# A change to a kernel

A Trainium2 kernel in Tile. Each change is traced through the code before it is run; then its result is given, and at the end why.

## The inputs

From the reference program:

~~~python
D_MODEL = 1024
BATCH = 1
SEQ = 1024
DEPTH = 2
HEAD_DIM = 64
A_WIDTH = D_MODEL // 2
A_HEADS = A_WIDTH // HEAD_DIM
CHUNK = 128
B_WIDTH = D_MODEL // 2
CONV_WIDTH = 31
IN_WIDTH = 2 * A_WIDTH + 2 * B_WIDTH
ATTN_HEADS = D_MODEL // HEAD_DIM
DILATED_PATTERNS = ((128, 1), (512, 4), (2048, 16))
BLOCK = 128
ROPE_THETA = 10000.0
D_FF = 2816
FFN_CONV_WIDTH = 3
EPS = 1e-6
NEG = -1e30
kernel_name = 'hybrid_gmlp_conformer_dilated_attn_block'
_drawn_inputs = setup_inputs
def setup_inputs(seed: int = 0) -> dict:
    key = jax.random.key(seed)
    keys = iter(jax.random.split(key, 32))
    n_even = (DEPTH + 1) // 2
    n_odd = DEPTH // 2
    f32 = jnp.float32
    def nrm(shape, scale):
        return jax.random.normal(next(keys), shape, f32) * scale
    def gain(shape):
        return 1.0 + nrm(shape, 0.02)
    return {
        'x': nrm((BATCH, SEQ, D_MODEL), 1.0),
        'even_norm_g': gain((n_even, D_MODEL)),
        'even_w_in': nrm((n_even, D_MODEL, IN_WIDTH), D_MODEL ** -0.5),
        'even_b_in': nrm((n_even, IN_WIDTH), 0.02),
        'even_v_ln_g': gain((n_even, A_WIDTH)),
        'even_v_ln_b': nrm((n_even, A_WIDTH), 0.02),
        'even_w_s': nrm((n_even, A_HEADS, CHUNK, CHUNK), CHUNK ** -0.5),
        'even_b_s': gain((n_even, A_HEADS, CHUNK)),
        'even_conv_w': nrm((n_even, CONV_WIDTH, B_WIDTH), CONV_WIDTH ** -0.5),
        'even_conv_b': nrm((n_even, B_WIDTH), 0.02),
        'even_conv_ln_g': gain((n_even, B_WIDTH)),
        'even_conv_ln_b': nrm((n_even, B_WIDTH), 0.02),
        'even_w_out': nrm((n_even, A_WIDTH + B_WIDTH, D_MODEL), (A_WIDTH + B_WIDTH) ** -0.5),
        'odd_norm_g': gain((n_odd, D_MODEL)),
        'odd_w_qkv': nrm((n_odd, D_MODEL, 3 * D_MODEL), D_MODEL ** -0.5),
        'odd_w_o': nrm((n_odd, D_MODEL, D_MODEL), D_MODEL ** -0.5),
        'ffn_norm_g': gain((DEPTH, D_MODEL)),
        'ffn_w_up': nrm((DEPTH, D_MODEL, 2 * D_FF), D_MODEL ** -0.5),
        'ffn_conv_w': nrm((DEPTH, FFN_CONV_WIDTH, 2 * D_FF), FFN_CONV_WIDTH ** -0.5),
        'ffn_conv_b': nrm((DEPTH, 2 * D_FF), 0.02),
        'ffn_w_down': nrm((DEPTH, D_FF, D_MODEL), D_FF ** -0.5),
        'final_norm_g': gain((D_MODEL,)),
    }
def setup_inputs(seed=0):
    import zlib
    import numpy as np
    out = dict(_drawn_inputs(seed))
    spreads = {}
    factors = {'even_norm_g': 3.247,
     'even_b_in': 3.333,
     'even_v_ln_g': 8.0,
     'even_v_ln_b': 8.0,
     'even_b_s': 6.438,
     'even_conv_b': 3.103,
     'even_conv_ln_g': 5.223,
     'even_conv_ln_b': 6.072,
     'odd_norm_g': 8.0,
     'ffn_norm_g': 3.229,
     'ffn_conv_b': 3.214,
     'final_norm_g': 2.74}
    for name, (base, spread) in spreads.items():
        noise = np.random.default_rng([zlib.crc32(name.encode()), seed]).standard_normal(out[name].shape)
        drawn = base * np.exp(spread * noise) if base else spread * noise
        out[name] = jnp.asarray(drawn.astype(out[name].dtype))
    for name, factor in factors.items():
        out[name] = (out[name] * factor).astype(out[name].dtype)
    return out
~~~

## The kernel

This version passes the check below. Parts that the changes do not touch are left out, as marked.

~~~python
from collections import deque
from contextlib import ExitStack
import numpy as np
import concourse.bass as bass
import concourse.tile as tile
from concourse import mybir
from concourse.masks import make_identity
from concourse._compat import with_exitstack
F32 = mybir.dt.float32
F32R = mybir.dt.float32r
AF = mybir.ActivationFunctionType
ALU = mybir.AluOpType
P = 128
D = 1024
S = 1024
NT = S // P
KT = D // P
HALF = 512
# ... lines 19 to 22 left out
CONV_W = 31
HD = 64
D_FF = 2816
NPAIR = D_FF // P
EPS = 1e-6
NEG = -1e30
# ... lines 29 to 35 stand in the diff
PAD = NP2
DMA_PAIRS = (8, 8, 8, 8)
DMA_PACE = 3
CLOSE_AT = 6
MERGE_STEPS = 6
MERGE_FROM = 32
# ... lines 42 to 47 left out
NORM_MORE = {"ffn0": (0,) * NT, "attn": (0, 0, 0, -1, 0, 1, 2, 2), "ffn1": (2,) * 7 + (4,)}
# ... lines 49 to 52 left out
W_OUT_AT = (1, 4, 5, 6)
# ... lines 54 to 63 left out
W_IN_AT = (8, 14)
# ... lines 65 to 71 left out
NKP = NPAIR // 2
# ... lines 73 to 78 left out
OPEN_AT = ((1, ("square", 0, 0)), (1, ("high", 1, 0)), (1, ("low", 1, 0)), (2, ("square", 0, 1)),
           (2, ("add", 0, 1)), (3, ("high", 1, 1)), (3, ("low", 1, 1)), (4, ("square", 0, 2)),
           (4, ("add", 0, 2)), (5, ("high", 1, 2)), (5, ("low", 1, 2)), (5, ("square", 0, 3)),
           (5, ("add", 0, 3)), (6, ("high", 1, 3)), (6, ("low", 1, 3)), (8, ("square", 1, 0)),
           (8, ("square", 1, 1)), (9, ("square", 1, 2)), (10, ("square", 1, 3)),
           (12, ("add", 1, 1)), (13, ("add", 1, 2)), (13, ("add", 1, 3)))
# ... lines 85 to 90 stand in the diff
class Ticker:
    def __init__(self):
        self.t = 0
        self.due = {}
        self.hooks = []
    def after(self, n, fn, late=0):
        self.due.setdefault(self.t + n, []).append((late, len(self.due), fn))
    def tick(self, n=1):
        for _ in range(n):
            self.t += 1
            for _, _, fn in sorted(self.due.pop(self.t, []), key=lambda e: e[0]):
# ... lines 102 to 104 left out
    def until(self, cond):
        guard = 0
        while not cond():
# ... lines 108 to 110 left out
    def drain(self):
        while self.due:
            self.tick()
class Meter:
# ... lines 115 to 117 left out
    def __getattr__(self, name):
        fn = getattr(self.eng, name)
        def call(*args, **kw):
            dst = kw["out"] if "out" in kw else args[name == "bn_stats"]
            n = 1
            for d in dst.shape[1:]:
# ... lines 124 to 131 left out
def block_kernel(ctx, tc, io, out):
# ... lines 133 to 138 left out
    after, tick = tk.after, tk.tick
    cpool = ctx.enter_context(tc.tile_pool(name="cpool", bufs=1))
    smpool = ctx.enter_context(tc.tile_pool(name="smpool", bufs=6))
    hpool = ctx.enter_context(tc.tile_pool(name="hpool", bufs=H_TILES))
# ... lines 143 to 145 left out
    dpool = ctx.enter_context(
        tc.tile_pool(name="dpool", bufs=1, space=bass.MemoryType.DRAM))
    uid = [0]
    def nm(base):
        uid[0] += 1
        return f"{base}_{uid[0]}"
    def stile(shape=(P, D), dt=F32, name="s"):
        return spool.tile(list(shape), dt, tag="s", name=nm(name))
    def bank(name="ps"):
        return pspool.tile([P, HALF], F32, tag="ps", name=nm(name))
    def htile(shape=(P, 2, D), dt=F32R, name="h"):
        return hpool.tile(list(shape), dt, tag="h", name=nm(name))
# ... lines 158 to 163 left out
    ident = cpool.tile([P, P], F32, tag="ident", name="ident")
    make_identity(nc, ident)
    mhalf = cpool.tile([P, 4], F32, tag="mhalf", name="mhalf")
    nc.gpsimd.memset(mhalf, -0.5)
    def param(key, shape, l=None):
        t = cpool.tile(list(shape), F32, tag=key, name=nm(key))
        nc.sync.dma_start(t, io[key] if l is None else io[key][l])
        return t
    def f32v(ap):
        return ap.bitcast(F32)
    def hi_of(hi, src):
        nc.scalar.copy(hi, src)
    def lo_of(lo, src, hi, eng=None):
        (eng or vec).tensor_tensor(lo, src, f32v(hi), op=ALU.subtract)
    def split(src, hi, lo, eng=None):
        hi_of(hi, src)
        lo_of(lo, src, hi, eng)
    class Weights:
        def __init__(self, groups):
            self.items = [s for g in groups for s in g]
            self.sizes = [len(g) for g in groups]
            self.gi = 0
            self.nf = 0
            self.raws = deque()
            self.parts = deque()
            self.lo_eng = None
            self.lo_at = 1
        def fetch(self):
            if self.nf < len(self.items):
# ... lines 193 to 195 left out
                self.raws.append(raw)
        def split_next(self, now=False):
            if not self.raws:
                self.fetch()
            if not self.raws:
                return
            raw = self.raws.popleft()
            hi, lo = hpair([P, D], "w")
            hi_of(hi, raw)
            def low():
                lo_of(lo, raw, hi, self.lo_eng)
                self.fetch()
            if now:
                low()
            else:
                after(self.lo_at, low)
            self.parts.append((hi, lo))
        def take(self, spread, delay=0, at=None):
            n = self.sizes[self.gi]
            self.gi += 1
# ... lines 216 to 222 stand in the diff
            return ws
    def mm3(out_ap, st, mv, first, last):
        nc.tensor.matmul(out_ap, st[0], mv[0], start=first, stop=False)
        nc.tensor.matmul(out_ap, st[0], mv[1], start=False, stop=False)
        nc.tensor.matmul(out_ap, st[1], mv[0], start=False, stop=last)
    def col(i):
        return slice(i, i + 1)
# ... lines 230 to 243 left out
    def load_gain(row):
        gb = stile(name="gb")
        nc.sync.dma_start(gb, io["norm_g"][row:row + 1, :].partition_broadcast(P))
# ... lines 247 to 249 left out
    class Normed:
        def __init__(self, raw=False):
            self.blocks = {}
            self.done = [0, 0]
# ... lines 254 to 258 left out
        def at(self, t):
            def pick(k, cs=slice(0, HALF)):
                hi, lo = self.block(t, k // 4)
                return hi[:, k % 4, cs], lo[:, k % 4, cs]
            return pick
        def wait(self, t):
            tk.until(lambda: self.done[t] == 4)
            return self.at(t)
    def rms_start(x_t):
# ... lines 268 to 270 left out
        def mean():
            vec.tensor_scalar(sm[:, 1:2], sm[:, 0:1], 1.0 / D, EPS,
# ... lines 273 to 284 left out
    def norm_tile(i, x_t, gb, hT, on_pool, more=0, at=None):
# ... lines 286 to 294 left out
        def d():
            st["ps"] = []
            for b in range(2):
                ps = bank("psn")
                for k in range(4):
                    ks = slice((4 * b + k) * P, (4 * b + k + 1) * P)
                    nc.tensor.transpose(ps[:, k * P:(k + 1) * P], st["xn"][:, ks], ident)
                st["ps"].append(ps)
        def e():
            c0 = (i % 4) * P
            src = st["ps"]
            if hT.raw is not None:
                hT.raw[i] = r = stile([P, 2, HALF], name="xr")
                for b, ps in enumerate(src):
                    nc.scalar.copy(r[:, b, :], ps)
                src = [r[:, b, :] for b in range(2)]
            for b, ps in enumerate(src):
                hh, hl = hT.block(i // 4, b)
                v = ps.rearrange("p (k t) -> p k t", k=4)
                split(v, hh[:, :, c0:c0 + P], hl[:, :, c0:c0 + P])
            hT.done[i // 4] += 1
        if at is not None:
            for (n, late), fn in zip(at, (a, lambda: st["mean"](), lambda: st["root"](), scale, d, e)):
# ... lines 318 to 324 left out
    class Opening:
        G, MS, Y0, T, R = 0, 8, 16, 24, 32
        def __init__(self):
            self.raw, self.squares, self.hT = {}, {}, Normed()
            self.sm = smpool.tile([P, P], F32, tag="lrow", name="stat", bufs=1)
            nc.sync.dma_start(self.sm[:, 0:KT], io["norm_gT"])
            self.scales, self.ready, self.parts = None, set(), set()
        def fetch(self, t, q):
            self.raw[(t, q)] = r = stile([P, 2, HALF], name="xT")
            src = io["xT"][2 * q:2 * q + 2, :, t * HALF:(t + 1) * HALF]
            nc.sync.dma_start(r, src.rearrange("k p c -> p k c"))
        def high(self, t, q):
            for z in range(2):
                k = 2 * q + z
                hh, _ = self.hT.block(t, k // 4)
                nc.scalar.activation(hh[:, k % 4, :], self.raw[(t, q)][:, z, :], AF.Copy,
                                     scale=self.sm[:, k:k + 1])
        def low(self, t, q):
            for z in range(2):
                k = 2 * q + z
                hh, hl = self.hT.block(t, k // 4)
                vec.scalar_tensor_tensor(hl[:, k % 4, :], self.raw[(t, q)][:, z, :],
                                         self.sm[:, k:k + 1], f32v(hh[:, k % 4, :]),
                                         op0=ALU.mult, op1=ALU.subtract)
            self.parts.add((t, q))
# ... lines 350 to 358 left out
        def stat(self, t):
            sm, c0 = self.sm, 4 * t
            st = {}
            def of(a):
                return slice(a + c0, a + c0 + 4)
            def a():
                st["ps"] = bank("pstat")
                ssq = self.squares.pop((t, 0))
                for i in range(4):
                    nc.tensor.transpose(st["ps"][:, i * P:(i + 1) * P],
                                        ssq[:, 0, i * P:(i + 1) * P], ident)
            def b():
                vec.reduce_sum(sm[:, of(self.MS)], st["ps"].rearrange("p (i c) -> p i c", i=4),
                               axis=mybir.AxisListType.X)
                vec.tensor_scalar(sm[:, of(self.MS)], sm[:, of(self.MS)], 1.0 / D, EPS,
# ... lines 374 to 377 left out
            def d():
                for i in range(4):
                    one = sm[:, self.R + c0 + i:self.R + c0 + i + 1]
                    nc.tensor.transpose(st["ps"][:, i * P:(i + 1) * P],
                                        one.to_broadcast([P, P]), ident)
            def e():
                if self.scales is None:
# ... lines 385 to 394 left out
        def units(self, ws, outs, done):
            for t in range(2):
                x = self.hT.at(t)
                for q in range(4):
                    tk.until(lambda: (t, q) in self.parts)
                    for n, (wh, wl) in enumerate(ws):
                        whv = wh.rearrange("p (k c) -> p k c", k=KT)
                        wlv = wl.rearrange("p (k c) -> p k c", k=KT)
                        if q == 0:
                            outs[(n, t)] = bank("psu")
                        for k in (2 * q, 2 * q + 1):
                            mm3(outs[(n, t)], (whv[:, k, :], wlv[:, k, :]), x(k),
                                k == 0, k == KT - 1)
                        yield
                self.hT.done[t] = 4
                for n in range(2):
                    after(1, lambda n=n, t=t: done(n, t))
    def up_units(hT, ws, outs, done=None):
        for t in range(2):
            x = hT.wait(t)
            for n, (wh, wl) in enumerate(ws):
                whv = wh.rearrange("p (k c) -> p k c", k=KT)
                wlv = wl.rearrange("p (k c) -> p k c", k=KT)
                ps = bank("psu")
                outs[(n, t)] = ps
                for k in range(KT):
                    mm3(ps, (whv[:, k, :], wlv[:, k, :]), x(k), k == 0, k == KT - 1)
                    if k == KT - 1 and done is not None:
                        after(1, lambda n=n, t=t: done(n, t))
                    if k % 2 == 1:
                        yield
    def drive(gen):
        for _ in gen:
            tick()
    def down_units(acts, ws, xs, then=None, to=None, tiles=range(NT), head=0):
        to = to or xs
        n = len(ws)
        units = [(i, t) for i in tiles for t in range(2)]
        banks = {}
        def part(u, js):
            i, t = u
            sl = slice(t * HALF, (t + 1) * HALF)
            for j in js:
                ah, al = acts[j]
                a = ah(i), al(i)
                if j == 0:
                    banks[u] = bank("psd")
                mm3(banks[u], a, (ws[j][0][:, sl], ws[j][1][:, sl]), j == 0, j == n - 1)
                if j % 2 == 1 and j < n - 1:
                    yield
        def close(u):
            i, t = u
            sl = slice(t * HALF, (t + 1) * HALF)
            ps = banks.pop(u)
            after(1, lambda: vec.tensor_tensor(to[i][:, sl], ps, xs[i][:, sl], op=ALU.add))
        for u in units[:head]:
            yield from part(u, range(n - 1))
            if n % 2 == 0:
                yield
        for m, u in enumerate(units[:head]):
            yield from part(u, (n - 1,))
            close(u)
            if m % 2 == 1:
                yield
# ... lines 459 to 468 left out
    def mix(x_src, opening, then, late):
        hT = opening.hT
# ... lines 471 to 504 left out
                    self.acc = stile([P, 2, HALF], name="acc")
# ... lines 506 to 586 left out
                            convs[c].acc = stile([P, 2, HALF], name="acc")
# ... lines 588 to 607 left out
        for c in range(NC4):
            outs, st = {}, {}
            def done(n, t, c=c, outs=outs, st=st):
# ... lines 611 to 629 left out
            ws = weights.take(3, at=None if c else W_IN_AT)
# ... lines 631 to 686 left out
        ws = weights.take(3)
        weights.lo_at = 2
        after(U_AHEAD, weights.split_next)
        slack[0] = V_SLACK
        for i in range(NT):
            x = hT.wait(i // 4)
            cs = slice((i % 4) * P, (i % 4 + 1) * P)
            ps = bank("psv")
            for k in range(KT):
                wh, wl = ws[k // 2]
# ... lines 697 to 765 left out
        for c in range(NC4):
            outs = {}
            def done(n, t, c=c, outs=outs):
# ... lines 769 to 776 left out
            if c < NC4 - 1:
                ws = weights.take(2)
                after(U_NEXT, weights.split_next)
            else:
                weights.lo_at = 1
                ws = weights.take(0, at=W_OUT_AT)
# ... lines 783 to 872 left out
        weights.lo_at = 1
        ws, f = weights.take(4), then(xs)
        for t in range(2):
            tk.until(lambda: all((t, cp) in ybs for cp in range(2)))
            drive(down_units([yb_view(k) for k in range(NC4)], ws, xs, f,
                             tiles=range(4 * t, 4 * t + 4)))
        tk.hooks.remove(background)
        tk.hooks.remove(yb_hook)
    class DownOperands:
        A = {"a11": 0, "a12": 1, "a22": 2, "s2": 3, "s3": 4, "s4": 5, "s1": 6}
        B = {"t1": 0, "t3": 1, "t4": 2, "t2": 3}
# ... lines 884 to 918 left out
        def load(self, a, b, n):
            t = stile([P, 2, HALF], name="ab")
            nc.sync.dma_start(t[:, 0, :], self.a[n, self.A[a]])
            if b in self.B:
                src = self.t[n, self.B[b]]
            else:
                k, h = 2 * n + int(b[1]) - 1, int(b[2]) - 1
                src = self.w[k * P:(k + 1) * P, h * HALF:(h + 1) * HALF]
            nc.sync.dma_start(t[:, 1, :], src)
            return t
    def ffn_up(l, acts):
        fcw = param("fcw", [P, 2 * NPAIR, 3], l)
        fcb = param("fcb", [P, 2 * NPAIR], l)
        raws = {}
        first = [[] for _ in range(N_PLAIN)]
        def fetch(j):
            if j < NPAIR:
                raws[j] = (stile(name="wr"), stile(name="wr"))
                for n in range(2):
                    src = io["w_up"][l, j + n * NPAIR].rearrange("p k c -> p (k c)")
# ... lines 939 to 976 left out
            hi, lo = stile(dt=F32R, name="wh"), stile(dt=F32R, name="wl")
# ... lines 978 to 986 left out
        def plain(j, hT):
            tk.until(lambda: len(first[j]) == 2)
            cv, outs = Conv(j), {}
            return up_units(hT, first[j], outs, lambda n, t: cv.put(n, t, outs[(n, t)]))
        prep = {}
        def split_s(src, shape=(P, 2, HALF)):
            hi, lo = stile(shape, F32R, name="wh"), stile(shape, F32R, name="wl")
            hi_of(hi, src)
            after(1, lambda: lo_of(lo, src, hi))
            return hi, lo
        def plan(j, lead, early=0):
# ... lines 998 to 1002 left out
            def gate_parts():
                g = two(raws[j][0])
                o["a1"] = split_s(g)
            def sums():
                g, v = two(raws[j][0]), two(raws[j][1])
# ... lines 1008 to 1015 left out
            def s3_parts():
                o["s3"] = split_s(two(raws[j][1]))
            def s4_parts():
                hl = stile([P, 2, HALF], F32R, name="w4")
                hi_of(hl[:, 0, :], o["s4r"][:, 0, :])
                after(1, lambda: lo_of(hl[:, 1, :], o["s4r"][:, 0, :], hl[:, 0, :]))
# ... lines 1022 to 1027 left out
        def product(ps, a, b, first, last, ks=(0, 1, 2, 3)):
# ... lines 1029 to 1048 left out
        def t_parts(i, m):
# ... lines 1050 to 1052 left out
            c = slice(i * P, (i + 1) * P)
            v = sums[i][m].rearrange("p (k t) -> p k t", k=4)
            split(v, hi[:, :, c], lo[:, :, c], pool if m == 4 else None)
        class Pair:
# ... lines 1057 to 1063 left out
            def p12(self):
                self.b, self.a = bank("psb"), bank("psa")
# ... lines 1066 to 1075 left out
            def p57(self):
                self.c = bank("psc")
# ... lines 1078 to 1084 left out
                def c22():
                    self.e = bank("pse")
# ... lines 1087 to 1102 left out
        def run(hT):
            tk.until(lambda: 1 in raws)
# ... lines 1105 to 1108 left out
            def as_they_come():
                while seen[0] < hT.done[1]:
# ... lines 1111 to 1113 left out
            for j in range(N_PLAIN):
                gens.append(plain(j, hT))
                for _ in range(8):
                    next(gens[j])
                    tick()
            hT.wait(1)
            as_they_come()
            tk.hooks.remove(as_they_come)
            for n, m in enumerate((2, 1, 3, 4)):
# ... lines 1123 to 1128 left out
            for j in range(N_PLAIN, NPAIR):
# ... lines 1130 to 1137 left out
                while tails:
# ... lines 1139 to 1144 left out
    def ffn_down(l, acts, x_src, tails, then, late):
        ops, raws = {}, {}
# ... lines 1147 to 1154 left out
        def part(q, n):
            raw = raws.pop((q, n)).rearrange("p z c -> p (z c)")
            if (q, n) in steps[-2:]:
                hi, lo = stile(dt=F32R, name="abh"), stile(dt=F32R, name="abl")
            else:
                hi, lo = hpair([P, D], "ab")
            hi_of(hi, raw)
            after(1, lambda: lo_of(lo, raw, hi))
            ops[(q, n)] = (hi, lo)
        def ahead(n_f, n_p, done):
            while todo_f and len(steps) - len(todo_f) < done + n_f:
                q, n = todo_f.popleft()
                raws[(q, n)] = acts.load(*prods[q][:2], n)
            while todo_p and len(steps) - len(todo_p) < done + n_p:
# ... lines 1169 to 1178 left out
        def one(q, n, i, ps, first, last):
            hi, lo = ops[(q, n)]
            c = slice(i * P, (i + 1) * P)
            for k, (a, b) in enumerate(((hi, hi), (hi, lo), (lo, hi))):
                nc.tensor.matmul(ps, a[:, c], b[:, HALF:D], start=first and k == 0,
# ... lines 1184 to 1193 left out
        while tails:
            tails.popleft()()
        for q, (_, _, name, new, blocks) in enumerate(prods):
            if new:
                banks[name] = [bank("psd") for _ in range(4)]
# ... lines 1199 to 1203 left out
            for m, (n, i) in enumerate(order):
                if n > seen:
# ... lines 1206 to 1211 left out
                    done = q * NKP + n
                    more = min(max(0, done - RAMP_AT) // 2, D_TAIL - 2)
                    ahead(5 + more, 0, done)
                    ahead(0, 3 + more, done)
# ... lines 1216 to 1223 left out
                        after(2 + 3 * i, lambda t=early[q] + i: f.early(t, 1))
                    if q == 5:
                        after(3 + 3 * i, lambda i=i: f(i))
                    elif end:
                        after(1, lambda i=i: f(4 + i), 1)
# ... lines 1229 to 1234 stand in the diff
        nc.gpsimd.dma_start(cos, io["cos"])
        nc.gpsimd.dma_start(sin, io["sin"])
        sets = {}
        big = deque()
        def big_step():
# ... lines 1240 to 1253 stand in the diff
                if not box:
                    box.append(stile(name=name))
                return box[0]
            return get
        def rotate(raw, fin_h, fin_l, at, put):
# ... lines 1259 to 1269 left out
            def add():
                vec.tensor_tensor(raw(), raw(), st["sw"], op=ALU.add)
                after(at[4] - at[3], hi, 1)
            def hi():
                st["rh"] = stile(dt=F32R, name="rh")
                hi_of(st["rh"], raw())
                after(1, lambda: fin_h(st["rh"]), 1)
                after(at[5] - at[4], lambda: put(lo), -1)
            def lo():
                st["rl"] = stile(dt=F32R, name="rl")
                lo_of(st["rl"], raw(), st["rh"])
                after(1, lambda: fin_l(st["rl"]))
            after(at[0], swap)
            for n, fn in zip(at[1:4], (m2, m1, add)):
                after(n, lambda fn=fn: put(fn))
        def stack(t, z, src, e):
            nc.sync.dma_start(f32v(t[z * HD:(z + 1) * HD, :]), f32v(src[e * HD:(e + 1) * HD, :]))
        def prepare(hp):
            sets[hp] = {}
            mine, rot = sets[hp], {}
# ... lines 1290 to 1315 left out
            def q_new():
                mine["qs"] = [stile(dt=F32R, name="st") for _ in range(2)]
            def q_lo(ql):
                if hp:
                    q_new()
                    stack(mine["qs"][0], 0, rot["qh"], 0)
                stack(mine["qs"][0], 1, ql, 0)
                if hp == 0:
                    k_stack(1, 0)
                    k_stack(1, 1)
                stack(mine["qs"][1], 0, rot["qh"], 1)
# ... lines 1327 to 1363 stand in the diff
            if hp not in lsum:
                lsum[hp] = smpool.tile([P, 16], F32, tag="lsum", name=nm("lsum"), bufs=2)
            sm = smpool.tile([P, 8], F32, tag="sma", name=nm("sma"))
            q = sets[hp]["q"][e][:, qi * P:(qi + 1) * P]
            kh, kl = sets[hp]["k"][e]
            pss = []
            cut = n - 256 if HALF < n < HALF + 256 else HALF
            for a, w in ((0, min(n, cut)), (cut, n - cut)):
                if w <= 0:
                    continue
                ws = max(w, 256)
                ps = bank("pss")
                nc.tensor.matmul(ps[:, :ws], q, kh[:, a:a + ws], start=True, stop=False)
                nc.tensor.matmul(ps[:, :ws], q, kl[:, a:a + ws], start=False, stop=True)
# ... lines 1378 to 1395 left out
        steps = [(hp, e, j, g) for hp in range(KT) for e in range(2) for j in JORDER
                 for g in range(j + 1)]
        first = {}
        for gi, (hp, e, j, g) in enumerate(steps):
            first.setdefault((hp, e, j), gi)
# ... lines 1401 to 1403 left out
        for (hp, e, j), gi in first.items():
            s_at.setdefault(gi - LEAD, []).append((hp, e, j, 0))
            s_at.setdefault(gi - LEAD + 1, []).append((hp, e, j, 1))
        ptiles = {}
        def do_scores(hp, e, j, odd):
# ... lines 1409 to 1415 left out
            elif ptiles[(hp, e, j)][1] is None:
# ... lines 1417 to 1421 left out
        def turn(hp, e, j, g):
            pa, pb = ptiles[(hp, e, j)]
            last = 2 * j + 1
            pt = bank("ppt")
# ... lines 1426 to 1428 left out
            for n, kb in enumerate(key_order(j, g)):
                ks = slice(kb * P, (kb + 1) * P)
# ... lines 1431 to 1433 left out
                else:
                    nc.tensor.transpose(pt[:, 256 * n:256 * n + P], pa[:, ks], ident)
                nc.tensor.transpose(pt[:, 256 * n + P:256 * n + 256], pb[:, ks], ident)
            after(1, lambda: hi_of(tt[:, 0, c:], pt[:, c:]))
            after(2, lambda: lo_of(tt[:, 1, c:], pt[:, c:], tt[:, 0, c:]))
        def key_order(j, g):
            return (2 * g + 1, 2 * g) if g == j else (2 * g, 2 * g + 1)
        def value(hp, e, j, g):
            v2 = sets[hp]["v"][e]
            half = j // 2
            new = j in (3, 0) and g == 0
            if new:
                pos[0] = bank("po")
            po = pos[0]
            c = slice((j % 2) * 256, (j % 2) * 256 + 256)
            tt = tts.pop((hp, e, j, g))
            last = 2 * j + 1
            for n, kb in enumerate(key_order(j, g)):
                for z in range(2):
                    nc.tensor.matmul(po[:, c], v2[:, kb, :], tt[:, z, 256 * n:256 * n + 256],
                                     start=(g == 0 and n == 0 and z == 0),
                                     stop=(g == j and n == 1 and z == 1))
            if j in (2, 1) and g == j:
                if hp not in outs_o:
                    outs_o[hp] = stile(name="o")
                o = outs_o[hp][e * HD:(e + 1) * HD, half * HALF:(half + 1) * HALF]
                def ev():
                    vec.tensor_tensor(o, po[HD:P, :], o, op=ALU.add)
                    if e == 1 and j == 1:
                        finish_pair(hp)
                after(1, lambda: nc.scalar.copy(o, po[0:HD, :]))
                after(2, ev)
        def finish_pair(hp):
# ... lines 1467 to 1471 left out
            def b():
                st["ps"] = bank("psl")
                nc.tensor.transpose(st["ps"][0:16, 0:P], ls, ident)
# ... lines 1475 to 1478 left out
            def d():
                st["r"] = r = stile(name="r")
                for e in range(2):
                    src = l_dram[hp, 8 * e:8 * e + 8, :].rearrange("a b -> (a b)")
                    nc.sync.dma_start(r[e * HD:(e + 1) * HD, :], src.partition_broadcast(HD))
            def f():
                vec.tensor_tensor(o, o, st["r"], op=ALU.mult)
                if hp == KT - 1:
                    oh, ol = hpair([P, S], "o")
                    split(o, oh, ol)
                    o_acts[hp] = tok_view(oh, ol)
                    return
                def low():
                    lo_of(o.bitcast(F32R), o, st["r"], pool)
                    for z, part in enumerate((st["r"], o)):
                        nc.sync.dma_start(o_dram[hp, z], part)
# ... lines 1495 to 1504 stand in the diff
            for z, part in enumerate((oh, ol)):
                nc.sync.dma_start(f32v(part), o_dram[hp, z])
            after(O_LAND, lambda: o_acts.__setitem__(hp, tok_view(oh, ol)))
        xs = []
        def all_units():
            for hp in range(KT - 1):
                yield from prepare(hp)
            def x_load(i):
                if i < 4 and i % 2 == 0:
                    xb.append(htile([P, 2, D], F32, "x"))
                xs.append(xb[i // 2][:, i % 2, :] if i < 4 else stile(name="x"))
                nc.sync.dma_start(xs[i], x_dram[i * P:(i + 1) * P, :])
            xb = []
# ... lines 1518 to 1525 stand in the diff
            while any(k not in o_acts for k in O_GROUPS[0]):
                yield "wait"
# ... lines 1528 to 1534 stand in the diff
            while state["done"] < state["want"] and not state["end"]:
                got = next(fill, "end")
                if got == "end":
# ... lines 1538 to 1544 stand in the diff
        for gi in range(-LEAD, 0):
            for a in s_at.get(gi, ()):
                do_scores(*a)
            feed(1)
            tick(2)
        per_tick = n_units / 40.0
        for gi, step in enumerate(steps):
            hp = step[0]
            for a in s_at.get(gi, ()):
                tk.until(lambda: "q" in sets[a[0]])
                do_scores(*a)
            if gi == (KT - 1) * 20:
                per_tick = LAST_RATE
                for k in range(len(O_GROUPS[0]), KT - 1):
                    after(8 * (k - len(O_GROUPS[0]) + 1), lambda k=k: o_fetch(k))
# ... lines 1560 to 1563 left out
            if gi >= VLAG:
                value(*steps[gi - VLAG])
# ... lines 1566 to 1570 left out
        while not state["end"]:
            feed(1)
            tick()
        xn = [stile(name="x") for _ in range(NT)]
        for n, ks in enumerate(O_GROUPS[1:]):
            tk.until(lambda: all(k in o_acts for k in ks))
            if ks is O_GROUPS[-1]:
# ... lines 1578 to 1580 left out
            down_group([o_acts[k] for k in ks], weights.take(4), xs if n == 0 else xn,
                       then(xn) if ks is O_GROUPS[-1] else None, to=xn)
# ... lines 1583 to 1585 left out
    def mix_groups():
        w_in = [io["w_in"][m].rearrange("p k c -> p (k c)") for m in range(16)]
        g = [[w_in[8 + c], w_in[12 + c]] for c in range(NC4)]
        g += [[io["w_v"][k] for k in range(4)]]
        g += [[w_in[c]] for c in range(NC4)]
        return g + [rows(io["w_out"], ks) for ks in ((0, 1, 2, 3), (4, 5, 6, 7))]
# ... lines 1592 to 1600 stand in the diff
               for ph in ("ffn0", "attn", "ffn1")}
    def norm_into(ph):
        gb = load_gain(gain_row[ph])
        hT = Normed(ph.startswith("ffn"))
        def then(xs):
# ... lines 1606 to 1610 left out
    def final(xs):
        gb = load_gain(4)
        st = {}
        def square(i, h):
# ... lines 1615 to 1618 left out
            sl = slice(h * HALF, (h + 1) * HALF)
            nc.scalar.activation(xn[:, sl], xs[i][:, sl], AF.Square,
                                 accum_out=sm[:, 5 * h:5 * h + 1])
            if h:
                vec.tensor_scalar(sm[:, 6:7], sm[:, 5:6], 1.0 / D, EPS,
                                  op0=ALU.mult, op1=ALU.add)
        def f(i):
            xn, sm = st[i]
            x_t = xs[i]
            def mean():
                vec.scalar_tensor_tensor(sm[:, 1:2], sm[:, 0:1], 1.0 / D, sm[:, 6:7],
                                         op0=ALU.mult, op1=ALU.add)
                inv_sqrt_seed(sm, col(1), col(2))
            def fin(t):
                sl = slice(t * HALF, (t + 1) * HALF)
# ... lines 1634 to 1644 left out
    weights = Weights(mix_groups())
    for q in range(4):
        if q < 2:
            weights.fetch()
# ... lines 1649 to 1657 left out
    for q in range(4):
        if q < 2:
            weights.split_next(True)
        opening.high(0, q)
        opening.low(0, q)
    for n, (fn, t, q) in OPEN_AT:
        after(n, lambda fn=fn, t=t, q=q: getattr(opening, fn)(t, q))
# ... lines 1665 to 1672 left out
    up = {}
    acts = {}
    def ffn_start(l):
        acts[l] = DownOperands(l)
        up[l] = ffn_up(l, acts[l])
        up[l][0]()
    def attn_start():
        nonlocal weights
        weights = Weights(attn_groups())
        for n in range(3):
            weights.fetch()
            after(6 + 2 * n, weights.split_next)
    nxt = Next("ffn0")
    mix(io["x"], opening, nxt.then, lambda: ffn_start(0))
    tails = up[0][1](nxt.hT)
    nxt = Next("attn")
    ffn_down(0, acts[0], x_drams["ffn0"], tails, nxt.then, attn_start)
    hT, nxt = nxt.hT, Next("ffn1")
    attention(x_drams["attn"], hT, nxt.then, lambda: ffn_start(1))
    tails = up[1][1](nxt.hT)
    ffn_down(1, acts[1], x_drams["ffn1"], tails, final, lambda: None)
    tk.drain()
def shape_constants():
# ... lines 1696 to 1700 left out
    inv = (10000.0 ** (-np.arange(HD // 2) / (HD // 2))).astype(np.float32)
# ... lines 1702 to 1707 left out
def layout(i):
    def up(w):
        k, n = w.shape[-2:]
        lead = w.shape[:-2]
        w = w.reshape(lead + (k // P, P, n // P, P))
        r = len(lead)
        return w.transpose(tuple(range(r)) + (r + 2, r + 1, r, r + 3))
    def chan(v):
        return v.reshape(-1, P).T
    w_in = i["even_w_in"][0]
    a = {
        "x": i["x"][0],
        "xT": i["x"][0].T.reshape(KT, P, S),
# ... lines 1721 to 1723 left out
        "w_in": up(w_in),
        "w_v": w_in[:, AW:2 * AW].reshape(4, 2, P, AW).transpose(0, 2, 1, 3).reshape(4, P, D),
        "b_in": chan(i["even_b_in"][0]),
        "b_v": i["even_b_in"][:, AW:2 * AW],
        "vln": np.concatenate([i["even_v_ln_g"], i["even_v_ln_b"]], axis=0),
        "w_sT": i["even_w_s"][0].transpose(2, 0, 1),
        "bs": i["even_b_s"][0].T,
        "cw": i["even_conv_w"][0].reshape(CONV_W, NC4, P).transpose(2, 1, 0),
        "cb": chan(i["even_conv_b"][0]),
# ... lines 1733 to 1739 stand in the diff
        "fcb": i["ffn_conv_b"].reshape(DEPTH, 2 * NPAIR, P).transpose(0, 2, 1),
        "w_down": i["ffn_w_down"],
    }
    return a
def kernel(**inputs):
    import concourse.bacc as _bacc
    from concourse.bass_utils import run_bass_kernel_spmd as _run
# ... lines 1747 to 1749 left out
    arrays, io = {}, {}
    for name, a in named.items():
        a = np.ascontiguousarray(a)
        arrays[f"in_{name}_dram"] = a
        io[name] = nc.dram_tensor(f"in_{name}_dram", a.shape, mybir.dt.from_np(a.dtype),
                                  kind="ExternalInput").ap()
    out = nc.dram_tensor("out_0_dram", (S, D), F32, kind="ExternalOutput").ap()
    with tile.TileContext(nc) as tc:
        block_kernel(tc, io, out)
    r = _run(nc, [arrays], core_ids=[0])
    return r.results[0]["out_0_dram"].reshape(1, S, D)
~~~

## The check

Each version is built for the chip and then run in the instruction-level simulator with its race detector on. The run must end, and the outputs must be finite and agree with the reference within bounds. A version can fail by a data race, a semaphore race, a deadlock, NaN or inf, wrong values, a read of memory that it has not written, or a refusal by the build. The simulator fills memory that was never written with NaN and refuses most reads of bytes that still belong to an earlier tile. Tile gives a tile its slot at its first write; tiles of one tag take their slots in the order in which the code first writes them, while other ready work may be reordered; a deadlock over slots is found when the kernel is built. The race detector takes semaphore waits and drains, with what follows from them, as order. Queue order serves between TensorE's matmuls and transposes, except in the row-tile case below; on another engine it does not order a compute instruction's write after an earlier compute instruction's read, whatever the distance. It also counts as data races, when nothing orders them, two engines on one PSUM bank and 32-partition quadrant, reads included; two matmuls from different row tiles of one tiling mode into one bank and quadrant; and two Pool instructions in which different Q7 cores both read or both write the same 16 partitions, the cores being counted from each operand's start partition. A wait on an engine's compute instruction covers its earlier compute instructions. Most reads of SBUF or PSUM bytes last written under another tensor's name are refused, padding included.

## Change 1, to the kernel above

~~~diff
--- before.py
+++ after.py
@@ -29,7 +29,7 @@
 O_LOW = 3
 O_LOW_LAST = 11
 O_LAND = 4
-X_O_AT = 19
+X_O_AT = 12
 X_O_PACE = 4
 O_GROUPS = ((0, 1, 2), (3, 4), (5, 6, 7))
 NP2 = (CONV_W + 1) // 2
@@ -85,6 +85,10 @@
 STAT_AT = (((12, "a"), (12, "b"), (13, "c"), (15, "d"), (15, "e"), (15, "f")),
            ((17, "a"), (17, "b"), (18, "c"), (21, "d"), (21, "e"), (21, "f")))
 N_PLAIN = 2
+V_TILES = ((0, 1, 2), (3, 4), (5, 6, 7))
+V_UNITS = 64
+V_W_AT = (4, 6, 8, 10)
+V_K_AT = (8,)
 W_O_AT = (1, 3, 11)
 ROTATE = (1, 6, 7, 8, 9, 10)
 ROTATE_FIRST = (1, 4, 3, 5, 6, 7)
@@ -216,7 +220,7 @@
             while len(self.parts) < n:
                 self.split_next(True)
             ws = [self.parts.popleft() for _ in range(n)]
-            if self.gi < len(self.sizes):
+            if at != () and self.gi < len(self.sizes):
                 left = self.sizes[self.gi] - len(self.parts)
                 for i in range(left):
                     after(at[i] if at else 1 + delay + i * spread, self.split_next)
@@ -1229,6 +1233,7 @@
         return xs
     def attention(x_dram, hT, then, late):
         o_dram = dpool.tile([KT, 2, P, S], F32, tag="o_dram", name="o_dram")
+        v_dram = dpool.tile([KT, 2, P, NT, P], F32, tag="v_dram", name="v_dram")
         l_dram = dpool.tile([KT, 16, P], F32, tag="l_dram", name="l_dram")
         mask, cos, sin = (stile(name=k) for k in ("mask", "cos", "sin"))
         nc.gpsimd.dma_start(mask, io["mask"])
@@ -1240,14 +1245,15 @@
             if big:
                 big.popleft()()
         tk.hooks.append(big_step)
-        def project(raws, fins, at=None):
-            ws = weights.take(4, at=at)
+        def begun(raws, fins):
             outs = {}
             def done(n, t):
                 nc.scalar.copy(raws[n]()[:, t * HALF:(t + 1) * HALF], outs[(n, t)])
                 if t == 1:
                     fins[n]()
-            yield from up_units(hT, ws, outs, done)
+            return outs, done
+        def project(raws, fins, at=None):
+            yield from up_units(hT, weights.take(4, at=at), *begun(raws, fins))
         def lazy(name):
             box = []
             def get():
@@ -1327,37 +1333,62 @@
                 stack(mine["qs"][1], 1, ql, 1)
                 mine["q"] = mine["qs"]
                 rot.clear()
-            rk, rq, rv = lazy("rk"), lazy("rq"), lazy("rv")
+            rk, rq = lazy("rk"), lazy("rq")
             at = ROTATE if hp else ROTATE_FIRST
             put = big.append if hp == 1 else (lambda fn: fn())
             fins = [lambda: rotate(rk, k_hi, k_lo, at, put),
                     lambda: rotate(rq, q_hi, q_lo, at, put)]
             if hp:
-                weights.lo_eng = pool
-            if hp:
                 yield from project([rk], fins[:1])
-                yield from project([rq], fins[1:])
-            def fin_v():
-                v2 = [stile([P, NT, P], F32R, name="v2") for _ in range(2)]
-                def half(t):
-                    pv = bank("pv")
-                    for i in range(4):
-                        c = (4 * t + i) * P
-                        nc.tensor.transpose(pv[:, i * P:(i + 1) * P], rv()[:, c:c + P], ident)
-                    def ev():
-                        pvv = pv.rearrange("p (t c) -> p t c", c=P)
-                        for e in range(2):
-                            o = v2[e][:, 4 * t:4 * t + 4, :]
-                            split(pvv[:, :, e * HD:(e + 1) * HD], o[:, :, 0:HD], o[:, :, HD:P])
-                        if t == 1:
-                            sets[hp]["v"] = v2
-                    after(1, ev)
-                after(1, lambda: half(0))
-                after(2, lambda: half(1))
-            if hp:
-                yield from project([rv], [fin_v], W_O_AT if hp == KT - 1 else None)
-            else:
-                yield from project([rk, rq, rv], [*fins, fin_v])
+                yield from project([rq], fins[1:], W_O_AT if hp == KT - 1 else None)
+                v_load(hp)
+                return
+            units = up_units(hT, weights.take(1, at=V_W_AT), *begun([rk, rq], fins))
+            for _ in range(8):
+                yield next(units)
+            vs = values_of(0, weights.take(1, at=()))
+            for _ in range(KT // 2 * len(V_TILES[0])):
+                yield next(vs)
+            yield from units
+            yield from vs
+            yield from values_of(1, weights.take(1, at=V_K_AT))
+            weights.lo_eng = pool
+        def values_of(half, ws):
+            for tiles in V_TILES:
+                acc = {}
+                hT.wait(tiles[-1] // 4)
+                for n, w in enumerate(ws):
+                    wh, wl = (a.rearrange("p (k c) -> p k c", k=2) for a in w)
+                    for i in tiles:
+                        if n == 0:
+                            acc[i] = bank("pv")
+                        x = hT.at(i // 4)
+                        for z in range(2):
+                            k = 2 * n + z
+                            mm3(acc[i], x(k, slice((i % 4) * P, (i % 4 + 1) * P)),
+                                (wh[:, z, :], wl[:, z, :]), k == 0, k == KT - 1)
+                        if n == 3:
+                            after(1, lambda i=i, ps=acc[i]: v_out(half, i, ps))
+                        if half == 0 and tiles is V_TILES[-1] and i == tiles[-1]:
+                            after(1, weights.split_next)
+                        yield
+        def v_out(half, i, ps):
+            t = stile([P, 4, 2, P], F32R, name="vt")
+            src = ps.rearrange("p (h e c) -> p h e c", h=4, e=2)
+            hi_of(t[:, :, :, 0:HD], src)
+            def low():
+                lo_of(t[:, :, :, HD:P], src, t[:, :, :, 0:HD])
+                for n in range(4):
+                    dst = v_dram[4 * half + n, :, :, i, :].rearrange("e p c -> p e c")
+                    nc.sync.dma_start(dst, f32v(t[:, n, :, :]))
+                if half == 0 and i == NT - 1:
+                    v_load(0)
+            after(1, low)
+        def v_load(hp):
+            v2 = [stile([P, NT, P], F32R, name="v2") for _ in range(2)]
+            for e in range(2):
+                nc.sync.dma_start(f32v(v2[e]), v_dram[hp, e])
+            sets[hp]["v"] = v2
         lsum = {}
         def scores(hp, e, qi, p):
             n = P * (qi + 1)
@@ -1495,10 +1526,10 @@
                 after(1, lambda: hi_of(st["r"].bitcast(F32R), o))
                 after(O_LOW if hp < KT - 2 else O_LOW_LAST, low)
             after(1, a)
-            after(2, b)
-            after(3, c)
-            after(4, d)
-            after(9, f)
+            after(3, b)
+            after(4, c)
+            after(5, d)
+            after(10, f)
         o_acts = {}
         def o_fetch(hp):
             oh, ol = hpair([P, S], "o")
@@ -1518,8 +1549,8 @@
             for n, _ in enumerate(prepare(KT - 1)):
                 if n == X_O_AT:
                     x_load(0)
-                if 20 <= n < 20 + len(O_GROUPS[0]):
-                    o_fetch(n - 20)
+                if X_O_AT < n <= X_O_AT + len(O_GROUPS[0]):
+                    o_fetch(n - X_O_AT - 1)
                 yield
             for i in range(1, NT):
                 after(1 + X_O_PACE * (i - 1), lambda i=i: x_load(i))
@@ -1528,7 +1559,7 @@
             weights.lo_eng = None
             yield from down_units([o_acts[k] for k in O_GROUPS[0]], weights.take(4, W_O_DELAY), xs)
         fill = all_units()
-        n_units = 24
+        n_units = 16
         state = {"done": 0, "want": 0.0, "end": False}
         def feed(n):
             state["want"] += n
@@ -1538,7 +1569,7 @@
                     state["end"] = True
                 state["done"] += 1
         AHEAD = 1.30
-        while state["done"] < n_units * AHEAD:
+        while state["done"] < n_units * AHEAD + V_UNITS:
             feed(1)
             tick()
         tk.until(lambda: "v" in sets[0])
@@ -1592,9 +1623,10 @@
     def attn_groups():
         g = []
         for hp in range(KT):
-            kqv = [io["w_qkv"][m].rearrange("p k c -> p (k c)")
-                   for m in (KT + hp, hp, 2 * KT + hp)]
-            g += [kqv] if hp == 0 else [[w] for w in kqv]
+            kq = [io["w_qkv"][m].rearrange("p k c -> p (k c)") for m in (KT + hp, hp)]
+            g += [[w] for w in kq] if hp else [kq]
+            if hp == 0:
+                g += [[io["w_ov"][4 * z + k] for k in range(4)] for z in range(2)]
         return g + [rows(io["w_o"], ks) for ks in O_GROUPS]
     gain_row = {"mix": 0, "attn": 1, "ffn0": 2, "ffn1": 3}
     x_drams = {ph: dpool.tile([S, D], F32, tag=f"x_{ph}", name=f"x_{ph}")
@@ -1733,7 +1765,9 @@
         "clng": chan(i["even_conv_ln_g"][0]),
         "clnb": chan(i["even_conv_ln_b"][0]),
         "w_out": i["even_w_out"][0],
-        "w_qkv": up(i["odd_w_qkv"][0]),
+        "w_qkv": up(i["odd_w_qkv"][0][:, :2 * D]),
+        "w_ov": i["odd_w_qkv"][0][:, 2 * D:].reshape(4, 2, P, 2, HALF)
+                .transpose(3, 0, 2, 1, 4).reshape(8, P, D),
         "w_o": i["odd_w_o"][0],
         "w_up": up(i["ffn_w_up"]),
         "fcw": i["ffn_conv_w"].reshape(DEPTH, 3, 2 * NPAIR, P).transpose(0, 3, 2, 1),
~~~

### Trace

1. The hunks, in order.
 - `X_O_AT` goes from 19 to 12. `V_TILES`, `V_UNITS`, `V_W_AT` and `V_K_AT` are new.
 - `take` skips prefetching when `at == ()`.
 - A DRAM tile `v_dram` [8,2,128,8,128] is added.
 - `begun` is split out of `project`.
 - The V projection with PE transposes goes. `values_of` (banks "pv"), `v_out` (tag "s", tile "vt") and `v_load` (tag "s", tiles "v2") replace it.
 - `finish_pair` moves b, c, d and f one tick later.
 - `o_fetch` moves to units 13 to 15.
 - `n_units` becomes 16, and the lead loop adds `V_UNITS`.
 - `attn_groups` and `layout` get `w_ov`; `w_qkv` shrinks to 2048 columns.

2. Weight groups. `attn_groups` yields [k0,q0], four of `w_ov`, four of `w_ov`, then [k1], [q1] and so on, then the O groups. `prepare` takes the pair (2), V half 0 (4) and V half 1 (4), then one each. Group order and take order agree. `w_qkv` now has 16 column tiles; indices `KT + hp` (8..15) and `hp` (0..7) stay inside.

3. Does `w_ov` hold what `values_of` reads? The reshape gives (n, z, p, half, c); `.transpose(3, 0, 2, 1, 4)` gives (half, n, p, z, c), so row 4·half+n holds [p,(z c)]. `rearrange("p (k c) -> p k c", k=2)` recovers z, and `k = 2 * n + z` is contraction block 2n+z. First trip: n=0, z=0, k=0, start set. Middle: n=1, z=1, k=3. Last: n=3, z=1, k=7, stop set. `pick(k, cs)` returns 128 token columns as the stationary operand; the output is 128 tokens by 512 fp32, one bank. The sums are right.

4. Prefetch trips. The take of the pair schedules at most four splits from `V_W_AT`, and `left` never exceeds 4. The second take passes `()` and schedules none. In half 0's last tile group, `i == tiles[-1]` is met once per n, so four splits of half 1 are made, each one tick after the last use of the half-0 weight of the same n. The last take has `left` at most 1, against the one entry of `V_K_AT`.
 Could a matmul be issued before `low` wrote its weight? `low` follows its split by `lo_at` ticks. The newest weight is n=3, used after nine tile units, and each unit has a tick in the lead loop. The low part is emitted first. A missing part is split with `now=True`, which writes both at once.

5. Slots of tag "h". The split of a half-1 weight follows the last read of its half-0 counterpart, and the pair's reads end in `yield from units` before that. So live weight pairs run to about six, then about five. `H_TILES` is left out, so no total can be formed. At the end, hT, three W_O weights, one projection weight, one x tile and three o pairs overlap before the last hT read, as they did at units 20 to 23 of the old 24. No growth shows there.

6. PSUM in `values_of`. At most three "pv" banks are open at a time, for example tiles 0,1,2. Each has its own chain of 24 matmuls in its own bank, so `start` on one cannot clear another's bits (the Trainium skill, PSUM page: `first_mm` clears a whole bank on its quadrants). `units` pauses after eight yields, when both t=0 banks have been finished. After the last k, `v_out` runs a tick later with `ps=acc[i]` bound, so the closure does not slip to a later tile. ScalarE reads the bank, then VectorE; both go through the tracked tile, so Tile orders them.

7. Operand legality in `v_out`. `src` is [128,4,2,64], the high output is `t[:, :, :, 0:HD]`, the low output `t[:, :, :, HD:P]`. Each has three free dimensions besides partitions, and `s3s3d3_tt` allows three. `lo_of` has one PSUM input (`src`) and one SBUF input, within the PSUM page's limit of one for VectorE. The default engine is `vec`, so GpSimd does not touch PSUM. `vt` has 1024 fp32 per partition, the same 4 KiB as the default "s" tile.

8. Who writes `v_dram` before the first read? For each tile i and n in 0..3, `v_dram[4 * half + n, :, :, i, :]` gets [2,128,128], viewed as p e c, from `t[:, n, :, :]`, also [128,2,128]. Columns split as h, e, c, so pair 4·half+h and head e land where expected. The last half-0 tile is i=7; its `low` issues its four writes and then calls `v_load(0)`, after tiles 0 to 6 were emitted. `v_load(0)` reads `v_dram[0, e]`, [128,8,128], all eight i written. Pairs 1 to 3 load later. Pairs 4 to 7 load after half 1, whose last `low` is two ticks after the end of `prepare(0)`; `v_load(4)` is four further pairs away.
 Is the DRAM round trip ordered? The Trainium skill's DMA page says the queue does not order a read after an earlier write. Both sides go through a `dpool` tile, whose accesses Tile tracks, so the load waits on the writes' completion.

9. `value` reads `v2[:, kb, :]` as stationary, expecting hi in columns 0..63 and lo in 64..127. `v_out` writes that layout, and partitions are tokens of block i, as the removed transposes gave. The old wait on `"v" in sets[0]` remains and is met by `v_load(0)`. For later pairs `v_load` runs when the generator resumes after its last q unit.

10. Unit counts. `prepare(0)` yields 16 + 32 + 32 = 80; the lead loop runs to 85 units, that is 20.8 + 64. Later pairs yield 8 + 8 = 16, matching `n_units`. At 16/40 units per tick, two ticks per step, pair hp's projections end near step 20·hp − 6. `tk.until` on `"q"` only ticks, so `LEAD` above that margin would stall the build; its value is left out, and nothing printed shows such a value. In the last pair n runs 0..15: x at 12, `o_fetch` 0..2 at 13, 14, 15, all reached. The `"wait"` loop therefore ends.

11. `W_O_AT` has three entries for an O group of three, now on the q take. `finish_pair` shifts all later stages alike, so bank "psl" is still written, copied and stored in sequence. `weights.lo_eng = pool` applies only to SBUF splits.

12. The riskiest new access is the load of `v2` from `v_dram`. It closes on the emission order in `low`, where `v_load(0)` follows the writes, and on the tracked DRAM tile. What remains open is hidden slot counts and `LEAD`; no printed line shows a failure. The forecast is that this version passes.

Verdict before the run: it passes the check (chance of passing: 76 in 100).

### Result

The version passed the check.

## Why change 1 passed

A near version deadlocked:

~~~text
DeadlockException: Deadlock detected!
Tile w_1027_7739 (needed by I-7740, InstTensorCopy from kernel.py::179) is waiting for a slot of tag 'h' of pool 'hpool' (bufs=14); all of that tag's slots are held by hTh_1005_7609, hTh_1007_7613, hTh_972_7391, hTh_974_7395, hTl_1006_7610, hTl_1008_7614, hTl_973_7392, hTl_975_7396, w_1013_7656, w_1019_7694, w_1021_7715, w_987_7488, w_989_7518, w_995_7550.
If the tiles on a line above must be live at the same time, raise bufs= for their tag or give some of them another tag.
  line 1791, in kernel: with tile.TileContext(nc) as tc:
~~~

From that version to this one:

~~~diff
--- before.py
+++ after.py
@@ -221,5 +221,5 @@
                 self.split_next(True)
             ws = [self.parts.popleft() for _ in range(n)]
-            if self.gi < len(self.sizes):
+            if at != () and self.gi < len(self.sizes):
                 left = self.sizes[self.gi] - len(self.parts)
                 for i in range(left):
@@ -1527,8 +1527,8 @@
                 after(O_LOW if hp < KT - 2 else O_LOW_LAST, low)
             after(1, a)
-            after(2, b)
-            after(3, c)
-            after(4, d)
-            after(9, f)
+            after(3, b)
+            after(4, c)
+            after(5, d)
+            after(10, f)
         o_acts = {}
         def o_fetch(hp):
~~~

The tightest place is tag 'h' while V half 0 is projected. The near version's message gives `bufs=14` and lists the holders: eight hT tiles (four hTh, four hTl) and six w tiles. Six matches the [k0,q0] pair plus the four weights of half 0.

In that version `take(1, at=())` meets an empty, hence falsy, tuple. `after(at[i] if at else 1 + delay + i * spread, self.split_next)` then schedules the four half-1 splits at ticks 1 to 4. The pair still has its t=1 units ahead, and the half-0 weights are read until the last tile group. A seventh weight, w_1027_7739, therefore finds no slot. Likely its copy holds back later ScalarE copies on which the matmuls that would free a slot depend; the message does not print that chain.

Here `if at != () and self.gi < len(self.sizes):` schedules nothing. Half-1 splits come only from `if half == 0 and tiles is V_TILES[-1] and i == tiles[-1]:`, after `yield from units` has issued the pair's last reads and one tick after the last use of the half-0 weight of the same n. Eight hT tiles plus at most six weights then fit 14. The deciding rule, that a tile waits for a free slot of its tag, comes from the message.

The trace in hindsight. The forecast was right. Steps 4 and 5 decided it: step 4 notes that the take with `()` "schedules none", and step 5 that the pair's reads end first and live pairs reach "about six". Two counts in the trace are off without changing the forecast. Step 5 has three o pairs overlapping hT before its last read, but `o_fetch(2)` runs at n = 15, after the last q unit has been emitted, so two come before that read; and only the four t=1 tiles of hT still have reads by n = 12, while all eight with the listed tiles would make 16, above 14. Step 5 could form no total because `H_TILES` is left out; the message supplies 14, and 8 + 6 fills it exactly. The trace did not ask what an empty tuple does without the new test, and named the `v_dram` load as riskiest instead. Step 10's margin rested on left-out lines of the main loop and on `LEAD`, and it left out the `LEAD` units that `feed(1)` takes in `for gi in range(-LEAD, 0):`; at its rate of 0.8 units per step these bring the end of a pair's projections about 1.25·`LEAD` steps earlier, so a larger `LEAD` does not use up that margin as the step says. The pass settles the doubts over slots and `LEAD` for the build and simulator; a chip was not run.

To carry over. When a change passes an empty tuple as a schedule to a prefetching helper, check whether the helper tests truth or `None`, and count the tag's live tiles at the first prefetched write against `bufs`.
